# A change to a kernel

A Trainium2 kernel in raw Bass. Each change is traced through the code before it is run; then its result is given, and at the end why.

## The inputs

From the reference program:

~~~python
D_MODEL = 1024
BATCH = 1
SEQ = 256
DEPTH = 2
PLE_DIM = 256
ROPE_THETA = 10000.0
EPS = 1e-6
NEG_INF = -1e30
HEAD_DIM = 64
A_HEADS = 8
A_KV_GROUPS = 2
A_CMP_LEN = 32
A_CMP_STRIDE = 16
A_CMP_HIDDEN = 256
A_SEL_LEN = 64
A_TOPK = 16
A_WINDOW = 512
A_Q_CHUNK = 128
A_FORCE_BONUS = 1e4
B_HEADS = 8
B_KV_HEADS = 2
B_WINDOW = 128
B_BLOCK = 128
C_HEADS = 8
C_Q_RANK = 256
C_KV_RANK = 256
C_NOPE = 64
C_ROPE = 32
C_V = 64
C_Q_BLOCK = 128
D_FF = int(math.ceil(8 * D_MODEL / 3 / 256)) * 256
A_Q = A_HEADS * HEAD_DIM
A_KV = A_KV_GROUPS * HEAD_DIM
A_GATES = A_HEADS * 3
B_Q = B_HEADS * HEAD_DIM
B_KV = B_KV_HEADS * HEAD_DIM
IN_SIZES = (A_Q, A_KV, A_KV, A_KV, A_KV, A_KV, A_KV, A_GATES, B_Q, B_KV, B_KV, C_Q_RANK, C_KV_RANK, C_ROPE)
IN_COLS = sum(IN_SIZES)
A_OUT = A_HEADS * HEAD_DIM
B_OUT = B_HEADS * HEAD_DIM
C_OUT = C_HEADS * C_V
MEM_LEN = 256
CONV_WIDTH = 4
SSD_D_INNER = D_MODEL
SSD_HEAD_DIM = 64
SSD_HEADS = SSD_D_INNER // SSD_HEAD_DIM
SSD_GROUPS = 2
def setup_inputs(seed=0):
    out = dict(first_inputs(seed))
    for name, value in second_inputs(seed + 1).items():
        if name != "x":
            out[name + "_2"] = value
    return out
def setup_inputs(seed=0):
    import zlib
    import numpy as np
    out = dict(_drawn_inputs(seed))
    spreads = {}
    factors = {'a_cmp_pos_k': 5.27,
     'b_sinks': 5.005,
     'c_q_norm': 5.286,
     'c_kv_norm': 3.265,
     'ple_norm': 3.438,
     'norm_xattn_2': 8.0,
     'norm_mem_2': 8.0,
     'norm_ffn_2': 7.651,
     'norm_final_2': 8.698,
     'ssd_conv_b_2': 3.256,
     'ssd_norm_2': 4.419,
     'ml_conv_b_2': 4.407,
     'ml_i_bias_2': 64.0,
     'ml_norm_2': 7.428,
     'hgrn_lb_logits_2': 8.0,
     'hgrn_norm_2': 6.205}
    for name, (base, spread) in spreads.items():
        noise = np.random.default_rng([zlib.crc32(name.encode()), seed]).standard_normal(out[name].shape)
        drawn = base * np.exp(spread * noise) if base else spread * noise
        out[name] = __import__('jax').numpy.asarray(drawn.astype(out[name].dtype))
    for name, factor in factors.items():
        out[name] = (out[name] * factor).astype(out[name].dtype)
    return out
~~~

## The kernel

This version passes the check below. Parts that the changes do not touch are left out, as marked.

~~~python
from contextlib import ExitStack, contextmanager
import numpy as np
import concourse.bass as bass
from concourse import mybir
F32 = mybir.dt.float32
F32R = mybir.dt.float32r
I32 = mybir.dt.int32
U32 = mybir.dt.uint32
ALU = mybir.AluOpType
ACT = mybir.ActivationFunctionType
AX = mybir.AxisListType.X
P = 128
# ... lines 13 to 19 left out
HD = 64
# ... lines 21 to 34 left out
    at, out = 0, {}
# ... lines 36 to 65 left out
        self.eng, self.sem, self.n = eng, sem, 0
# ... lines 67 to 79 left out
class Split:
    HIGH_SLOTS = 3
    def __init__(self, k, ph, start, without=0):
        self.k, self.ph = k, ph
        self.first, self.last = ph.first_chunk, k.next_chunk - without
# ... lines 85 to 110 left out
    def parts(self, v, block):
        cols = slice(block % CHUNK_BLOCKS * BLK, (block % CHUNK_BLOCKS + 1) * BLK)
# ... lines 113 to 129 left out
    def sem(self, what):
        if what not in self.sems:
            self.sems[what] = self.kern.nc.alloc_semaphore(name=f"{self.name}_{what}_{self.kern.n_phases}")
        return self.sems[what]
# ... lines 134 to 143 left out
class Kernel:
    def __init__(self, nc, dram, stack):
# ... lines 146 to 159 left out
        self.ident = sb("ident", [P, P])
# ... lines 161 to 174 left out
        self.ps = stack.enter_context(nc.psum_tensor("ps", [P, 8, BLK], F32))
# ... lines 176 to 185 left out
    def at(self, start, *shape):
        n = int(np.prod(shape))
        assert start + n <= ARENA, (start, shape)
        view = self.arena[:, start:start + n]
        if len(shape) > 1:
            names = "abcde"[:len(shape)]
            view = view.rearrange(f"p ({' '.join(names)}) -> p {' '.join(names)}",
                                  **{c: s for c, s in zip(names[1:], shape[1:])})
        return view, -(-(start + n) // 8) * 8
# ... lines 195 to 251 left out
    def linear_tok(self, pe, ph, lin, xT, widths=None, split=None):
        self._linear(pe, ph, lin, xT, False, widths, split)
    def linear_T(self, pe, ph, lin, xT, split=None):
# ... lines 255 to 289 left out
    def take(self, eng, ph, lin, n, release=True):
# ... lines 291 to 297 left out
    def transposes(self, pe, ph, name, groups, banks):
        for i, group in enumerate(groups):
            if i >= len(banks):
                pe.wait_ge(ph.sem(f"{name}_copied"), i - len(banks) + 1)
            for src, col in group:
                p, f = src.shape[0], int(np.prod(src.shape[1:]))
                last = pe.transpose(self.ps[0:f, banks[i % len(banks)], col:col + p], src, self.ident[0:p, 0:p])
# ... lines 305 to 308 left out
    def rstd_vector_before(self, dve, ph, link, ss, ms, width, tag=""):
        ins = dve.tensor_scalar(ms, ss, 1.0 / width, EPS, ALU.mult, ALU.add)
        ins.then_inc(ph.sem("mean_ready" + tag), 1)
    def rstd_scalar(self, act, ph, link, ms, y, tag="", turn=1):
        act.wait_ge(ph.sem("mean_ready" + tag), turn)
        act.activation(y, ms, ACT.Sqrt).then_inc(ph.sem("rough_ready" + tag), 1)
    def rstd_vector_after(self, dve, ph, link, ms, y, t, tag="", turn=1):
# ... lines 316 to 324 left out
def norm_phase(k, name, src, gain, dst, loads=None, out_tok=None, source=None, scratch=0, parts=None):
    with k.phase(name) as ph:
# ... lines 327 to 332 left out
        with k.engines(ph) as block:
# ... lines 334 to 342 left out
            def _(act):
# ... lines 344 to 348 left out
                if parts is not None:
                    for i in range(len(jobs)):
                        act.wait_ge(ph.sem("gained"), i + 1)
                        tiles = slice(2 * i, 2 * i + 2)
                        act.activation(parts[0][:, tiles, :], dst[:, tiles, :], ACT.Copy).then_inc(ph.sem("high"), 1)
            @block.vector
            def _(dve):
# ... lines 356 to 367 left out
                def low(i):
                    dve.wait_ge(ph.sem("high"), i + 1)
                    tiles = slice(2 * i, 2 * i + 2)
                    dve.tensor_tensor(parts[1][:, tiles, :], dst[:, tiles, :], parts[0][:, tiles, :].bitcast(F32), ALU.subtract)
                for i in range(len(jobs)):
                    bank = k.turned(dve, ph, "h", i, banks)
                    dve.tensor_tensor(dst[:, 2 * i:2 * i + 2, :], bank.rearrange("p (a t) -> p a t", a=2),
# ... lines 375 to 387 left out
def constants_phase(k):
    with k.phase("constants") as ph:
# ... lines 390 to 399 left out
        with k.engines(ph) as block:
# ... lines 401 to 409 left out
            def _(pool):
                link = Chain(pool, ph.sem("pool_chain"))
                for tile, value in ((k.ident, 0.0), (k.ones, 1.0), (k.causal, 0.0), (k.band, 0.0),
# ... lines 413 to 419 left out
                select(k.ident[:], ALU.not_equal, 1.0, 0, [[-1, P]], 1)
# ... lines 421 to 518 left out
def project_phase(k, z):
    with k.phase("project") as ph:
# ... lines 521 to 527 left out
        with k.engines(ph) as block:
# ... lines 529 to 549 left out
            def _(dve):
# ... lines 551 to 570 left out
                for i in range(7):
                    bank = k.turned(dve, ph, "heads", i, [6, 7])
# ... lines 573 to 575 left out
                    dve.tensor_copy(dst.rearrange("p a t -> p (a t)"), bank[:, 0:n]
# ... lines 577 to 598 left out
def latent_phase(k, z):
    with k.phase("latent") as ph:
# ... lines 601 to 608 left out
        with k.engines(ph) as block:
# ... lines 610 to 644 left out
            def _(dve):
                link = Chain(dve, ph.sem("dve_chain"))
                for g in range(2):
                    steps = z.kvcT[:, g, :].rearrange("p (n s) -> p s n", s=16)
                    for a in range(2):
                        for kv in range(2):
                            rows, at = slice(HD * kv, HD * kv + HD), (2 * kv + g) * N_CMP
# ... lines 652 to 659 left out
                for i in range(2):
                    bank = k.turned(dve, ph, "latents", i, [4, 5])
                    gain = k.p1(("cq_norm", "ckv_norm")[i])
                    dve.tensor_tensor(z.cT[:, 2 * i:2 * i + 2, :], bank.rearrange("p (a t) -> p a t", a=2),
# ... lines 664 to 692 left out
                for i in range(8):
                    bank = k.turned(dve, ph, "c", i, [4, 5])
                    dst = (z.qcT if i < 4 else z.kcT)[0:96, 2 * (i % 4):2 * (i % 4) + 2, :]
                    dve.tensor_copy(dst.rearrange("p a t -> p (a t)"), bank[0:96, :]).then_inc(ph.sem("c_copied"), 1)
            @block.tensor
            def _(pe):
# ... lines 699 to 716 left out
                for j in range(2):
                    last = pe.transpose(k.ps[:, 7, j * n4:(j + 1) * n4], hid[:, j * P:(j + 1) * P], k.ident[0:n4, 0:n4])
# ... lines 719 to 743 left out
def attention_phase(k, name, batches, probs, probsT, sums, nmax, out_banks):
    nb = len(batches)
    with k.phase(name) as ph:
# ... lines 747 to 750 left out
        with k.engines(ph) as block:
            @block.tensor
            def _(pe):
                def scores(b):
                    bt = batches[b]
                    if b >= 2:
                        pe.wait_ge(ph.sem("scores_masked"), b - 1)
                    for h in range(4):
                        for c in range(bt.contract):
                            last = pe.matmul(scores_ps(b)[:, h, 0:bt.n_keys], bt.q(h, c), bt.key(h, c),
                                             start=(c == 0), stop=(c == bt.contract - 1))
                    last.then_inc(ph.sem("scores_ready"), 1)
                def turn(b):
# ... lines 764 to 767 left out
                    for i, (k0, n) in enumerate(bt.key_tiles):
                        for h in range(4):
                            last = pe.transpose(k.ps[0:n, 4 + i, h * P:(h + 1) * P], probs[:, b % 3, h, k0:k0 + n], k.ident[:])
# ... lines 771 to 786 left out
                scores(0)
                scores(1)
                for b in range(nb):
                    if b + 2 < nb:
                        scores(b + 2)
# ... lines 792 to 1026 left out
def first_layer(k):
# ... lines 1028 to 1036 left out
    for g in range(2):
        rows = slice(HD * g, HD * g + HD)
        for m in range(MT):
            toks = slice(m * P, (m + 1) * P)
# ... lines 1041 to 1043 left out
            heads = slice(4 * g, 4 * g + 4)
            q_a = lambda h, c, rows=rows, toks=toks: z.qaT[rows, h, toks]
            q_b = lambda h, c, rows=rows, toks=toks: z.qbT[rows, h, toks]
            q_c = lambda h, c, g=g, toks=toks: z.qcT[0:96, 4 * g + h, toks]
            keys = lambda i, n=n_keys, rows=rows: (lambda h, c: z.keysT[rows, i, 0:n])
            vals = lambda i, g=g: (lambda h, kt, j: z.values[:, kt, 2 * i + g, :])
            outs = [z.oT[rows, i, :, toks] for i in range(3)]
# ... lines 1051 to 1162 left out
def ssd_phase(k, z):
    with k.phase("ssd") as ph:
# ... lines 1165 to 1185 left out
        with k.engines(ph) as block:
# ... lines 1187 to 1190 left out
            def _(act):
# ... lines 1192 to 1198 left out
                for i in range(4):
                    bank = k.turned(act, ph, "x", i, [6, 7])
                    m, j = i // 2, i % 2
                    act.activation(xs[:, m, 8 * j:8 * j + 8, :].rearrange("p a b -> p (a b)"), bank, ACT.Copy
                                   ).then_inc(ph.sem("x_copied"), 1)
                bank = k.turned(act, ph, "x", 4, [6, 7])
                act.activation(bmat.rearrange("p a b -> p (a b)"), bank[:, 0:G * N], ACT.Copy).then_inc(ph.sem("x_copied"), 1)
# ... lines 1206 to 1244 left out
                    if c == 1:
                        dve.wait_ge(ph.sem("diag_done"), 1)
                    rows = k.ps[:, 0:4, :].rearrange("p a (h l) -> p (a h) l", l=P)
                    link(dve.tensor_tensor(decay, rows, bc(k.upper_add[:].unsqueeze(1), [P, 16, P]), ALU.add))
                    dve.sem_inc(ph.sem("decay_masked"), 1)
                    dve.wait_ge(ph.sem("decay_exp"), c + 1)
                    dve.wait_ge(ph.sem("cb_done"), c + 1)
                    for g in range(G):
                        part = decay[:, 8 * g:8 * g + 8, :]
                        link(dve.tensor_tensor(part, bc(k.ps[:, 5, g * P:(g + 1) * P].unsqueeze(1), [P, 8, P]), part, ALU.mult))
                    dve.sem_inc(ph.sem("mixing_ready"), 1)
                    if c == 0:
                        late = ya[:, 1]
                        link(dve.tensor_tensor(late, xdt[:, 0], bc(dend.unsqueeze(2), [P, 16, HP]), ALU.mult))
                        dve.sem_inc(ph.sem("late_ready"), 1)
                        dve.wait_ge(ph.sem("states_done"), 1)
                        link(dve.tensor_copy(states, k.ps[:, 0:2, :]))
                        dve.sem_inc(ph.sem("states_ready"), 1)
                    dve.wait_ge(ph.sem("diag_done"), c + 1)
                    out = z.ya[:, c]
                    link(dve.tensor_tensor(ya[:, c], xs[:, c], bc(d_skip.unsqueeze(2), [P, 16, HP]), ALU.mult))
                    link(dve.tensor_tensor(out, k.ps[:, 6:8, :].rearrange("p a b -> p (a b)"), out, ALU.add))
                    dve.sem_inc(ph.sem("diag_taken"), 1)
                    if c == 1:
                        for g in range(G):
                            dve.wait_ge(ph.sem("carried_done"), 1)
                            link(dve.tensor_tensor(yoff.rearrange("p (h d) -> p h d", h=8),
                                                   k.ps[:, 2 + g, :].rearrange("p (h d) -> p h d", h=8),
                                                   bc(ecs[:, 8 * g:8 * g + 8].unsqueeze(2), [P, 8, HP]), ALU.mult))
                            half = z.ya[:, 1, g * 512:(g + 1) * 512]
                            link(dve.tensor_tensor(half, half, yoff, ALU.add))
                link(dve.tensor_tensor(z.ya, z.ya, z.z, ALU.mult))
                dve.sem_inc(ph.sem("y_ready"), 1)
                dve.wait_ge(ph.sem("squares_summed"), 1)
                k.rstd_vector_before(dve, ph, link, ss, ms, 512)
                k.rstd_vector_after(dve, ph, link, ms, y, t)
                link(dve.tensor_tensor(z.ya.rearrange("p m (g d) -> p m g d", g=2), z.ya.rearrange("p m (g d) -> p m g d", g=2),
                                       bc(y.rearrange("p (m g) -> p m g", m=MT).unsqueeze(3), [P, MT, 2, 512]), ALU.mult))
            @block.tensor
            def _(pe):
                k.transposes(pe, ph, "x", jobs, [6, 7])
                pe.wait_ge(ph.sem("dta_ready"), 1)
                for c in range(MT):
                    pe.matmul(k.ps[:, 4, 16 * c:16 * c + 16], k.upper[:], dta[:, c, :], start=True, stop=True)
                pe.matmul(k.ps[:, 4, 32:48], k.ones[:], dta[:, 0, :], start=True, stop=True).then_inc(ph.sem("cumsum_done"), 1)
                for c in range(MT):
                    if c == 1:
                        pe.wait_ge(ph.sem("states_ready"), 1)
                    for h in range(16):
                        last = pe.matmul(k.ps[:, h // 4, (h % 4) * P:(h % 4 + 1) * P], bc(dta[:, c, h:h + 1], [P, P]),
                                         k.upper[:], start=True, stop=True)
                    last.then_inc(ph.sem("rows_done"), 1)
                    for g in range(G):
                        last = pe.matmul(k.ps[:, 5, g * P:(g + 1) * P], z.xcT[:, 8 + g, c * P:(c + 1) * P],
                                         z.xcT[:, 10 + g, c * P:(c + 1) * P], start=True, stop=True)
                    last.then_inc(ph.sem("cb_done"), 1)
                    pe.wait_ge(ph.sem("mixing_ready"), c + 1)
                    if c == 1:
                        pe.wait_ge(ph.sem("diag_taken"), 1)
                    for h in range(16):
                        last = pe.matmul(k.ps[:, 6 + h // 8, (h % 8) * HP:(h % 8 + 1) * HP], decay[:, h, :], xdt[:, c, h, :],
                                         start=True, stop=True)
                    last.then_inc(ph.sem("diag_done"), 1)
                    if c == 0:
                        pe.wait_ge(ph.sem("late_ready"), 1)
                        for g in range(G):
                            last = pe.matmul(k.ps[:, g, :], bmat[:, g, :], z.ya[:, 1, g * 512:(g + 1) * 512], start=True, stop=True)
                        last.then_inc(ph.sem("states_done"), 1)
                    else:
                        for g in range(G):
                            last = pe.matmul(k.ps[:, 2 + g, :], z.xcT[:, 10 + g, P:2 * P], states[:, g, :], start=True, stop=True)
                        last.then_inc(ph.sem("carried_done"), 1)
def mlstm_phase(k, z):
    with k.phase("mlstm") as ph:
        H, DH = 4, 256
        lq, lk, lv = (ph.linear(n, grouped=False) for n in ("ml_wq", "ml_wk", "ml_wv"))
        a = z.shared
        qT, a = k.at(a, KT, T)
        kT, a = k.at(a, KT, T)
        v, a = k.at(a, MT, H, DH + 1)
# ... lines 1325 to 1331 stand in the diff
        it, logf, bcum, r, mt, at_, emt, rb = (st(i).rearrange("p (m h) -> p m h", m=MT) for i in range(8))
        tmp, mintra, bend, rmax, m_prev, wt, den, bmt = (st(8 + i) for i in range(8))
        tmp2 = tmp.rearrange("p (m h) -> p m h", m=MT)
        ss, ms, y, t = (st(16 + i) for i in range(4))
        bias = k.p2("small_bias")[:, 16:24]
        w = lambda lin: k.ring[:, lin.chunk0 % SLOTS, :].rearrange("p (h a e) -> p h a e", h=H, a=2)
        xc = z.xcT[:, XBC_T:20, :]
        with k.engines(ph) as block:
            @block.sync
            def _(sp):
                k.load_ahead(sp, ph)
            @block.scalar
            def _(act):
                link = Chain(act, ph.sem("act_chain"))
                act.wait_ge(ph.sem("neg_abs_ready"), 1)
                link(act.activation(tmp2, tmp2, ACT.Exp))
                link(act.activation(tmp2, tmp2, ACT.Ln, bias=1.0))
                act.sem_inc(ph.sem("log_ready"), 1)
                for i in range(4):
                    act.wait_ge(ph.sem("qk_done"), i + 1)
                    dst = (qT if i < 2 else kT)[:, 4 * (i % 2):4 * (i % 2) + 4, :].rearrange("p a t -> p (a t)")
                    act.activation(dst, k.ps[:, 2 * (i % 2):2 * (i % 2) + 2, :].rearrange("p a b -> p (a b)"), ACT.Copy,
                                   scale=1.0 if i < 2 else DH ** -0.5).then_inc(ph.sem("qk_copied"), 1)
                for i in range(2):
                    act.wait_ge(ph.sem("v_done"), i + 1)
                    act.activation(v[:, i, :, 0:DH], k.ps[:, 2 * i:2 * i + 2, :].rearrange("p a (h d) -> p (a h) d", h=2), ACT.Copy
                                   ).then_inc(ph.sem("v_copied"), 1)
                act.wait_ge(ph.sem("weights_arg"), 1)
                act.activation(wt[:, 0:H], wt[:, 0:H], ACT.Exp).then_inc(ph.sem("weights_exp"), 1)
                act.wait_ge(ph.sem("steady"), 1)
# ... lines 1362 to 1371 stand in the diff
                for i in range(2 * H):
                    c, h = divmod(i, H)
                    link(act.activation(num[:, 0:DH], z.yb[:, c, h * DH:(h + 1) * DH], ACT.Square, accum_out=ss[:, i:i + 1]))
                act.sem_inc(ph.sem("squares_summed"), 1)
                k.rstd_scalar(act, ph, link, ms, y)
            @block.gpsimd
            def _(pool):
                pool.memset(v[:, :, :, DH:DH + 1], 1.0).then_inc(ph.sem("ones_column"), 1)
            @block.vector
            def _(dve):
                link = Chain(dve, ph.sem("dve_chain"))
                link(dve.tensor_tensor(it, z.small[:, :, 16:20], bc(bias[:, 0:4].unsqueeze(1), [P, MT, H]), ALU.add))
                link(dve.tensor_tensor(logf, z.small[:, :, 20:24], bc(bias[:, 4:8].unsqueeze(1), [P, MT, H]), ALU.add))
                link(dve.tensor_scalar(tmp2, logf, -1.0, None, ALU.mult))
                dve.tensor_tensor(tmp2, tmp2, logf, ALU.min).then_inc(ph.sem("neg_abs_ready"), 1)
                link(dve.tensor_scalar(logf, logf, 0.0, None, ALU.min))
                dve.wait_ge(ph.sem("log_ready"), 1)
                link(dve.tensor_tensor(logf, logf, tmp2, ALU.subtract))
                dve.sem_inc(ph.sem("logf_ready"), 1)
                dve.wait_ge(ph.sem("cumsum_done"), 1)
                link(dve.tensor_copy(bcum, k.ps[:, 4, 0:8].rearrange("p (m h) -> p m h", m=MT)))
                link(dve.tensor_copy(bend[:, 0:H], k.ps[:, 4, 8:12]))
                link(dve.tensor_tensor(r, it, bcum, ALU.subtract))
                dve.sem_inc(ph.sem("r_ready"), 1)
                dve.wait_ge(ph.sem("rows_done"), 1)
                rows = [k.ps[:, 4 + c, :].rearrange("p (h s) -> p h s", h=H) for c in range(MT)]
                link(dve.tensor_reduce(rmax[:, 0:H], rows[0], AX, ALU.max))
                link(dve.tensor_scalar(rmax[:, 0:H], rmax[:, 0:H], 0.0, None, ALU.max))
                link(dve.tensor_tensor(wt[:, 0:H], r[:, 0, :], rmax[:, 0:H], ALU.subtract))
                dve.sem_inc(ph.sem("weights_arg"), 1)
                link(dve.memset(m_prev[:, 0:H], 0.0))
                link(dve.tensor_tensor(m_prev[:, H:2 * H], bend[:, 0:H], rmax[:, 0:H], ALU.add))
                for i in range(2 * H):
                    c, h = divmod(i, H)
                    link(dve.tensor_tensor(num[:, 0:P], rows[c][:, h, :], k.causal[:, P:2 * P], ALU.add))
                    link(dve.tensor_reduce(mintra[:, i:i + 1], num[:, 0:P], AX, ALU.max))
                b8, m8, a8 = st(2), st(4), st(5)
                link(dve.tensor_tensor(mintra, mintra, m_prev, ALU.max))
                link(dve.tensor_tensor(m8, mintra, b8, ALU.add))
                link(dve.tensor_tensor(bmt, b8, m8, ALU.subtract))
                link(dve.tensor_tensor(a8, bmt, m_prev, ALU.add))
                dve.sem_inc(ph.sem("steady"), 1)
                dve.wait_ge(ph.sem("weights_exp"), 1)
                dve.wait_ge(ph.sem("k_done"), 1)
                link(dve.tensor_scalar(wt[:, 0:H], wt[:, 0:H], DH ** -0.5, None, ALU.mult))
                link(dve.tensor_tensor(kw, k.ps[:, 0:2, :].rearrange("p a (h d) -> p (a h) d", h=2),
                                       bc(wt[:, 0:H].unsqueeze(2), [P, H, DH]), ALU.mult))
                dve.sem_inc(ph.sem("kw_ready"), 1)
                dve.wait_ge(ph.sem("steady_exp"), 1)
# ... lines 1421 to 1446 stand in the diff
                k.rstd_vector_after(dve, ph, link, ms, y, t)
                link(dve.tensor_tensor(z.yb, z.yb, z.og, ALU.mult))
                heads = z.yb.rearrange("p m (h d) -> p m h d", h=H)
                link(dve.tensor_tensor(heads, heads, bc(y.rearrange("p (m h) -> p m h", m=MT).unsqueeze(3), [P, MT, H, DH]), ALU.mult))
            @block.tensor
            def _(pe):
                for i in range(4):
                    lin = lq if i < 2 else lk
                    if i % 2 == 0:
                        k.wait_chunk(pe, lin.chunk0)
                    if i >= 2:
                        pe.wait_ge(ph.sem("qk_copied"), i - 1)
                    for f in range(4):
                        h, e = divmod(4 * (i % 2) + f, 2)
                        for d in range(2):
                            last = pe.matmul(k.ps[:, 2 * (i % 2) + f // 2, (f % 2) * T:(f % 2 + 1) * T],
                                             w(lin)[:, h, d, e * P:(e + 1) * P], xc[:, 2 * h + d, :], start=(d == 0), stop=(d == 1))
                    last.then_inc(ph.sem("qk_done"), 1)
                pe.wait_ge(ph.sem("logf_ready"), 1)
                for c in range(MT):
                    pe.matmul(k.ps[:, 4, 4 * c:4 * c + 4], k.upper[:], logf[:, c, :], start=True, stop=True)
                pe.matmul(k.ps[:, 4, 8:12], k.ones[:], logf[:, 0, :], start=True, stop=True).then_inc(ph.sem("cumsum_done"), 1)
                pe.wait_ge(ph.sem("qk_copied"), 4)
                pe.sem_inc(k.ring_free[lq.chunk0 % SLOTS], 1)
                k.wait_chunk(pe, lv.chunk0)
                for c in range(MT):
                    for h in range(H):
                        for d in range(2):
                            last = pe.matmul(k.ps[:, 2 * c + h // 2, (h % 2) * DH:(h % 2 + 1) * DH],
                                             z.xmT[:, 2 * h + d, 3 + c * P:3 + (c + 1) * P], w(lv)[:, h, d, :], start=(d == 0), stop=(d == 1))
                    last.then_inc(ph.sem("v_done"), 1)
                pe.wait_ge(ph.sem("r_ready"), 1)
                for c in range(MT):
                    for h in range(H):
                        last = pe.matmul(k.ps[:, 4 + c, h * P:(h + 1) * P], bc(r[:, c, h:h + 1], [P, P]), k.ident[:], start=True, stop=True)
                last.then_inc(ph.sem("rows_done"), 1)
                pe.wait_ge(ph.sem("v_copied"), 2)
                pe.sem_inc(k.ring_free[lv.chunk0 % SLOTS], 1)
                for h in range(H):
                    for d in range(2):
                        last = pe.matmul(k.ps[:, h // 2, (h % 2) * DH:(h % 2 + 1) * DH], xc[:, 2 * h + d, 0:P], w(lk)[:, h, d, :],
                                         start=(d == 0), stop=(d == 1))
                last.then_inc(ph.sem("k_done"), 1)
                pe.wait_ge(ph.sem("kw_ready"), 1)
                pe.sem_inc(k.ring_free[lk.chunk0 % SLOTS], 1)
                pe.wait_ge(ph.sem("ones_column"), 1)
                for j in range(8):
                    if j >= 2:
                        pe.wait_ge(ph.sem("state_copied"), j - 1)
                    h, d = divmod(j, 2)
# ... lines 1497 to 1514 stand in the diff
                        for d in range(2):
                            pe.matmul(k.ps[:, 1, 0:DH + 1], qT[:, 2 * h + d, toks], state[:, h, d, :], start=(d == 0), stop=(d == 1))
                    pe.wait_ge(ph.sem("qkT_ready"), i + 1)
                    pe.matmul(k.ps[:, 0, 0:DH + 1], qkT, v[:, c, h, :], start=True, stop=True).then_inc(ph.sem("out_done"), 1)
def mixer_out_phase(k, name, sources, gains, lin_name, at, spare):
    with k.phase(name) as ph:
        lin = ph.linear(lin_name)
        mixT, _ = k.at(at, KT * len(sources), T)
        mix_low, _ = k.at_parts(at, KT * len(sources), T)
        mix_high, a = k.at_parts(spare, KT * len(sources), T)
        split = Split(k, ph, a)
        jobs = [j for s in sources for j in feature_groups(s, 0, KT)]
        banks = [4, 5, 6, 7]
        with k.engines(ph) as block:
            @block.sync
            def _(sp):
                k.load_ahead(sp, ph)
            @block.tensor
            def _(pe):
                k.transposes(pe, ph, "mix", jobs, banks)
                pe.wait_ge(ph.sem("mix_low"), len(jobs))
                k.linear_tok(pe, ph, lin, (mix_high, mix_low), split=split)
            @block.scalar
            def _(act):
                for i in range(len(jobs)):
                    act.wait_ge(ph.sem("mix_copied"), i + 1)
                    act.activation(mix_high[:, 2 * i:2 * i + 2, :], mixT[:, 2 * i:2 * i + 2, :], ACT.Copy).then_inc(ph.sem("mix_high"), 1)
                split.high_for(act, lin, 1)
            @block.vector
            def _(dve):
                def low(i):
                    dve.wait_ge(ph.sem("mix_high"), i + 1)
                    part = slice(2 * i, 2 * i + 2)
                    dve.tensor_tensor(mix_low[:, part, :], mixT[:, part, :], mix_high[:, part, :].bitcast(F32), ALU.subtract
                                      ).then_inc(ph.sem("mix_low"), 1)
                for i in range(len(jobs)):
                    bank = k.turned(dve, ph, "mix", i, banks)
                    dst = mixT[:, 2 * i:2 * i + 2, :]
                    src = bank.rearrange("p (a t) -> p a t", a=2)
                    gain = gains[i // 4]
                    if gain is None:
                        ins = dve.tensor_copy(dst, src)
                    else:
                        ins = dve.tensor_tensor(dst, src, bc(gain[:, 2 * (i % 4):2 * (i % 4) + 2].unsqueeze(2), [P, 2, T]), ALU.mult)
                    ins.then_inc(ph.sem("mix_copied"), 1)
                    if i >= 1:
                        low(i - 1)
                low(len(jobs) - 1)
                add_to_x(k, dve, ph, lin, split)
class TilesOdd:
    def __init__(self, k):
        a = 0
        self.h_parts = (k.at_parts(a, KT, T)[0], k.hT_low)
        self.y, a = k.at(a, MT, D)
        self.v, a = k.at(a, MT, D)
        self.gate, a = k.at(a, MT, D)
        self.mixer = a
        self.fT, a = k.at(a, KT, T)
        self.kT, a = k.at(a, KT, T)
        self.qT, a = k.at(a, KT, T)
        self.e1, a = k.at(a, KT, T)
        self.e2, a = k.at(a, KT, T)
        self.reset, a = k.at(a, KT * T)
        self.lb, a = k.at(a, KT)
        self.oml, a = k.at(a, KT)
        self.t1, a = k.at(a, KT)
        self.t2, a = k.at(a, KT)
        shared = a
        self.in_end = a
        self.att, a = k.at(shared, 8, P)
        self.kd, a = k.at(a, MT, 8, P)
        self.state, a = k.at(a, 2, 8, P)
        self.adec, a = k.at(a, 8, 4)
def odd_in_phase(k, z):
    with k.phase("odd_in") as ph:
        lf, lq, lv, lg = (ph.linear(n) for n in ("hgrn_f", "hgrn_q", "hgrn_v", "hgrn_g"))
        logits = k.p2("lb_logits", DEPTH)
        e = z.e1
        parts = z.h_parts
        split = Split(k, ph, z.in_end)
        with k.engines(ph) as block:
            @block.sync
            def _(sp):
                k.load_ahead(sp, ph)
            @block.tensor
            def _(pe):
                k.linear_T(pe, ph, lf, parts, split)
# ... lines 1602 to 1611 left out
            def _(act):
# ... lines 1613 to 1630 left out
                for n in range(2):
                    split.high_for(act, lq, n)
                    pair, free = k.take(act, ph, lq, n)
                    act.activation(z.qT[:, 4 * n:4 * n + 4, :].rearrange("p a t -> p (a t)"), pair.rearrange("p a b -> p (a b)"), ACT.Silu
# ... lines 1635 to 1644 left out
            def _(dve):
# ... lines 1646 to 1661 left out
                link(dve.tensor_tensor(z.kT, e, z.fT, ALU.mult))
                dve.sem_inc(ph.sem("f_sigmoid"), 1)
                link(dve.tensor_tensor(z.kT, z.kT, bc(z.oml.unsqueeze(2), [P, KT, T]), ALU.mult))
# ... lines 1665 to 1670 left out
def hgrn_phase(k, z):
    with k.phase("hgrn") as ph:
# ... lines 1673 to 1676 left out
        kT = z.kT.rearrange("p h (c l) -> p (h c) l", l=HD)
# ... lines 1678 to 1681 left out
        with k.engines(ph) as block:
# ... lines 1683 to 1686 left out
            def _(dve):
# ... lines 1688 to 1691 left out
                link(dve.tensor_tensor(e1, e1, kT, ALU.mult))
# ... lines 1693 to 1696 left out
                link(dve.tensor_tensor(qg, qg, z.qT, ALU.mult))
                link(dve.tensor_tensor(z.qT, z.qT, z.e2, ALU.mult))
                link(dve.tensor_tensor(z.kT, z.kT, z.fT, ALU.mult))
# ... lines 1700 to 1711 left out
                for c in range(1, 4):
                    dve.wait_ge(ph.sem("local_done"), c)
                    new, old = z.state[:, c % 2], z.state[:, (c + 1) % 2]
# ... lines 1715 to 1724 left out
                    rows = slice(HD * (c % 2), HD * (c % 2) + HD)
# ... lines 1726 to 1736 left out
            def _(act):
# ... lines 1738 to 1747 left out
                for i in range(4):
                    bank = k.turned(act, ph, "kd", i, [4, 5])
                    act.activation(z.kd[:, i // 2, 4 * (i % 2):4 * (i % 2) + 4, :].rearrange("p a b -> p (a b)"), bank, ACT.Copy
                                   ).then_inc(ph.sem("kd_copied"), 1)
                act.wait_ge(ph.sem("y_ready"), 1)
                for i in range(16):
                    m, h = divmod(i, 8)
# ... lines 1755 to 1760 left out
            def _(pe):
# ... lines 1762 to 1764 left out
                for m in range(MT):
                    toks = slice(m * P, (m + 1) * P)
                    if m == 1:
                        pe.wait_ge(ph.sem("att_masked"), 1)
                    for h in range(8):
                        last = pe.matmul(k.ps[:, h // 4, (h % 4) * P:(h % 4 + 1) * P], z.kT[:, h, toks], z.qT[:, h, toks], start=True, stop=True)
# ... lines 1771 to 1779 left out
                for c in range(3):
                    rows, m = slice(HD * (c % 2), HD * (c % 2) + HD), c // 2
# ... lines 1782 to 1789 left out
                    out = slice(HD * (n % 2), HD * (n % 2) + HD)
                    for h in range(8):
                        last = pe.matmul(k.ps[out, 4 + h // 4, (h % 4) * P:(h % 4 + 1) * P], qg[:, h, n * HD:(n + 1) * HD], z.state[:, n % 2, h, :],
                                         start=True, stop=True)
                    last.then_inc(ph.sem("carried_done"), 1)
def cross_attention(k, layer):
# ... lines 1796 to 1798 left out
    qT, a = k.at(a, KT, T)
    kT, a = k.at(a, KT, T)
# ... lines 1801 to 1810 left out
    norm_phase(k, "norm_mem", qT.rearrange("p a t -> p (a t)").rearrange("p (m d) -> p m d", m=MT), k.p2("norm_mem"), memT,
               source=k.dram["mem"], scratch=a, parts=(mem_high, mem_low))
    with k.phase("xa_in") as ph:
        lq, lk, lv = (ph.linear(n) for n in ("xa_q", "xa_k", "xa_v"))
        split = Split(k, ph, a)
        with k.engines(ph) as block:
# ... lines 1817 to 1825 left out
            def _(act):
                for lin, dst in ((lq, qT), (lk, kT)):
# ... lines 1828 to 1840 left out
    for m in range(MT):
        toks = slice(m * P, (m + 1) * P)
        batches.append(Batch(lambda h, c, toks=toks: qT[:, 2 * h + c, toks], lambda h, c: kT[:, 2 * h + c, :],
                             lambda h, kt, j: v[:, kt, h * T + j * P:h * T + (j + 1) * P], T, T ** -0.5, oT[:, :, toks],
# ... lines 1845 to 1865 left out
class Peer:
    def __init__(self, k):
# ... lines 1868 to 1884 left out
        self.qT, a = k.at(a, 16, T)
# ... lines 1886 to 1888 left out
        self.scores = [self.scores0, self.scores1]
# ... lines 1890 to 1892 left out
        for values, to, at in jobs:
            link.note(dve.max(to[:, 0:8], values))
        link.sync()
        for values, to, at in jobs:
            link.note(dve.max_index(at[:, 0:8], to[:, 0:8], values))
        link.sync()
        for values, to, at in jobs:
            link.note(dve.match_replace(values, to[:, 0:8], values, -3e38))
        link.sync()
        for values, to, at in jobs:
            link.note(dve.max(to[:, 8:16], values))
        link.sync()
        for values, to, at in jobs:
            link.note(dve.max_index(at[:, 8:16], to[:, 8:16], values))
        link.sync()
    def keys(self, dve, link, m, which):
        self.top16(dve, link, [(self.scores[m][:, hp, :], self.best[:, m, hp, :], self.raw[:, hp, :]) for hp in which])
# ... lines 1910 to 1934 left out
    def finish(self, dve, ph, link, m):
        slots = slice(m * SLOTS_PER_TOKEN, (m + 1) * SLOTS_PER_TOKEN)
        link.note(dve.scalar_tensor_tensor(out=self.index[:, slots], in0=self.part[:, 0], scalar=float(PE_KEYS), in1=self.part[:, 1],
                                           op0=ALU.mult, op1=ALU.add))
# ... lines 1939 to 1960 left out
def peer(k, layer):
# ... lines 1962 to 1964 left out
    with k.phase("peer_route") as ph:
        lq, sub = ph.linear("peer_q"), ph.linear("subkeys", grouped=False)
        split = Split(k, ph, z.route_end, without=1)
        with k.engines(ph) as block:
# ... lines 1969 to 1976 left out
            def _(pe):
# ... lines 1978 to 1981 left out
                for m in range(MT):
                    for hp in range(16):
                        last = pe.matmul(k.ps[:, 4 * m + hp // 4, (hp % 4) * P:(hp % 4 + 1) * P], z.qT[:, hp, m * P:(m + 1) * P],
                                         keys[:, hp * P:(hp + 1) * P], start=True, stop=True)
                    last.then_inc(ph.sem("scores_done"), 1)
            @block.scalar
            def _(act):
                link = Chain(act, ph.sem("act_chain"))
                for n in range(4):
                    split.high_for(act, lq, n)
                    pair, free = k.take(act, ph, lq, n)
                    link(act.activation(z.qT[:, 4 * n:4 * n + 4, :].rearrange("p a t -> p (a t)"), pair.rearrange("p a b -> p (a b)"), ACT.Copy))
                    act.sem_inc(free, 1)
                    act.sem_inc(ph.sem("queries_ready"), 1)
                for m in range(MT):
                    act.wait_ge(ph.sem("scores_done"), m + 1)
                    act.activation(z.scores[m].rearrange("p a b -> p (a b)"), k.ps[:, 4 * m:4 * m + 4, :].rearrange("p a b -> p (a b)"), ACT.Copy
# ... lines 1999 to 2128 left out
    both = np.stack([gate.reshape(D, FF_T // 2, 256), up.reshape(D, FF_T // 2, 256)], axis=2).reshape(D, -1)
# ... lines 2130 to 2198 left out
~~~

## The check

Each version is built for the chip and then run in the instruction-level simulator with its race detector on. The run must end, and the outputs must be finite and agree with the reference within bounds. A version can fail by a data race, a semaphore race, a deadlock, NaN or inf, wrong values, a read of memory that it has not written, or a refusal by the build. The simulator fills memory that was never written with NaN and refuses most reads of bytes that still belong to an earlier tile.

## Change 1, to the kernel above

~~~diff
--- before.py
+++ after.py
@@ -1325,7 +1325,7 @@
         kw, a = k.at(a, H, DH)
         state, a = k.at(a, H, 2, DH + 1)
         g, a = k.at(a, 2, P)
-        qk, a = k.at(a, P)
+        qk, a = k.at(a, 2, P)
         qkT, a = k.at(a, P)
         num, a = k.at(a, DH + 1)
         st = lambda i, n=8: k.stat[:, i // 8, 8 * (i % 8):8 * (i % 8) + n]
@@ -1362,10 +1362,13 @@
                 link(act.activation(at_, at_, ACT.Exp))
                 link(act.activation(emt, mt, ACT.Exp, scale=-1.0))
                 act.sem_inc(ph.sem("steady_exp"), 1)
-                for i in range(2 * H):
-                    c, h = divmod(i, H)
+                def exp_of(i):
                     act.wait_ge(ph.sem("g_ready"), i + 1)
                     act.activation(g[:, i % 2, :], g[:, i % 2, :], ACT.Exp, bias=bmt[:, i:i + 1]).then_inc(ph.sem("g_exp"), 1)
+                exp_of(0)
+                for i in range(2 * H):
+                    if i + 1 < 2 * H:
+                        exp_of(i + 1)
                     act.wait_ge(ph.sem("qk_turned"), i + 1)
                     act.activation(qkT, k.ps[:, 6, 0:P], ACT.Copy).then_inc(ph.sem("qkT_ready"), 1)
                 act.wait_ge(ph.sem("hid_ready"), 1)
@@ -1421,26 +1424,34 @@
                 for j in range(8):
                     dve.wait_ge(ph.sem("state_done"), j + 1)
                     dve.tensor_copy(state[:, j // 2, j % 2, :], k.ps[:, 2 * (j % 2), 0:DH + 1]).then_inc(ph.sem("state_copied"), 1)
-                for i in range(2 * H):
+                def mix(i):
                     c, h = divmod(i, H)
-                    if i >= 2:
-                        dve.wait_ge(ph.sem("mixed"), i - 1)
                     link(dve.tensor_tensor(g[:, i % 2, :], rows[c][:, h, :], k.causal[:, P:2 * P], ALU.add))
                     dve.sem_inc(ph.sem("g_ready"), 1)
                     dve.wait_ge(ph.sem("g_exp"), i + 1)
                     dve.wait_ge(ph.sem("scores_done"), i + 1)
-                    dve.tensor_tensor(qk, k.ps[:, 7, 0:P], g[:, i % 2, :], ALU.mult).then_inc(ph.sem("mixed"), 1)
+                    if i >= 2:
+                        dve.wait_ge(ph.sem("qk_turned"), i - 1)
+                    dve.tensor_tensor(qk[:, i % 2], k.ps[:, 7 - 4 * (i % 2), 0:P], g[:, i % 2, :], ALU.mult
+                                      ).then_inc(ph.sem("mixed"), 1)
+                def take_out(i):
+                    c, h = divmod(i, H)
                     dve.wait_ge(ph.sem("out_done"), i + 1)
                     link(dve.tensor_copy(num, k.ps[:, 0, 0:DH + 1]))
                     if c == 1:
                         link(dve.scalar_tensor_tensor(out=num, in0=k.ps[:, 1, 0:DH + 1], scalar=a8[:, i:i + 1], in1=num,
                                                       op0=ALU.mult, op1=ALU.add))
+                    dve.sem_inc(ph.sem("out_taken"), 1)
                     link(dve.tensor_scalar(den[:, i:i + 1], num[:, DH:DH + 1], -1.0, None, ALU.mult))
                     link(dve.tensor_tensor(den[:, i:i + 1], den[:, i:i + 1], num[:, DH:DH + 1], ALU.max))
                     link(dve.tensor_tensor(den[:, i:i + 1], den[:, i:i + 1], st(6)[:, i:i + 1], ALU.max))
                     link(dve.reciprocal(den[:, i:i + 1], den[:, i:i + 1]))
                     link(dve.tensor_scalar(z.yb[:, c, h * DH:(h + 1) * DH], num[:, 0:DH], den[:, i:i + 1], None, ALU.mult))
-                    dve.sem_inc(ph.sem("out_taken"), 1)
+                mix(0)
+                for i in range(2 * H):
+                    if i + 1 < 2 * H:
+                        mix(i + 1)
+                    take_out(i)
                 dve.sem_inc(ph.sem("hid_ready"), 1)
                 dve.wait_ge(ph.sem("squares_summed"), 1)
                 k.rstd_vector_before(dve, ph, link, ss, ms, DH)
@@ -1497,18 +1508,25 @@
                     pe.matmul(k.ps[:, 2 * (j % 2), 0:DH + 1], kw[:, h, d * P:(d + 1) * P], v[:, 0, h, :], start=True, stop=True
                               ).then_inc(ph.sem("state_done"), 1)
                 pe.wait_ge(ph.sem("state_copied"), 8)
+                def scores(i):
+                    c, h = divmod(i, H)
+                    toks = slice(c * P, (c + 1) * P)
+                    if i >= 2:
+                        pe.wait_ge(ph.sem("mixed"), i - 1)
+                    for d in range(2):
+                        last = pe.matmul(k.ps[:, 7 - 4 * (i % 2), 0:P], qT[:, 2 * h + d, toks], kT[:, 2 * h + d, toks],
+                                         start=(d == 0), stop=(d == 1))
+                    last.then_inc(ph.sem("scores_done"), 1)
+                scores(0)
                 for i in range(2 * H):
                     c, h = divmod(i, H)
                     toks = slice(c * P, (c + 1) * P)
-                    if i >= 1:
-                        pe.wait_ge(ph.sem("mixed"), i)
-                    for d in range(2):
-                        last = pe.matmul(k.ps[:, 7, 0:P], qT[:, 2 * h + d, toks], kT[:, 2 * h + d, toks], start=(d == 0), stop=(d == 1))
-                    last.then_inc(ph.sem("scores_done"), 1)
+                    if i + 1 < 2 * H:
+                        scores(i + 1)
                     pe.wait_ge(ph.sem("mixed"), i + 1)
                     if i >= 1:
                         pe.wait_ge(ph.sem("qkT_ready"), i)
-                    pe.transpose(k.ps[:, 6, 0:P], qk, k.ident[:]).then_inc(ph.sem("qk_turned"), 1)
+                    pe.transpose(k.ps[:, 6, 0:P], qk[:, i % 2], k.ident[:]).then_inc(ph.sem("qk_turned"), 1)
                     if i >= 1:
                         pe.wait_ge(ph.sem("out_taken"), i)
                     if c == 1:
~~~

### Trace

1. The hunks in order.
   - Hunk 1: `qk` grows from `[P]` to `[2, P]`; `qkT` and `num` move up.
   - Hunk 2: ACT puts the Exp in `exp_of(i)` and runs it one head ahead of the `qkT` copy (`g`, `g_ready`, `g_exp`, `qk_turned`, `qkT_ready`).
   - Hunk 3: DVE splits into `mix(i)` and `take_out(i)`. The own-engine wait on `mixed` goes, a wait on `qk_turned` comes, scores are read from bank `7 - 4 * (i % 2)`, and `out_taken` is raised earlier.
   - Hunk 4: PE splits out `scores(i)`, one head ahead, into bank 7 (even) or 3 (odd). The wait `mixed >= i` becomes `mixed >= i - 1`, and the transpose reads `qk[:, i % 2]`.

2. Hunk 1, shapes. `k.at(a, 2, P)` gives a [128, 2, 128] view, so `qk[:, i % 2]` is [128, 128], a legal matrix input to the transpose and output for DVE. Growth is 128 floats, 512 bytes per partition. The values of `z.shared` and ARENA are left out, so no total can be formed. `qkT` and `num` are rederived from `a`, so they do not overlap `qk`.

3. Bank 3: is anything still using it when `scores(1)` writes? Its users in this phase are the q/k projections (banks 2 and 3 for odd i) and the v matmuls of c=1 (banks 2 and 3). Their ACT reads raise `qk_copied` to 4 and `v_copied` to 2, and PE waits `pe.wait_ge(ph.sem("v_copied"), 2)` well before. The k matmuls use banks 0 and 1, the state matmuls banks 0 and 2, `rows` banks 4 and 5, the transpose bank 6, the outputs banks 0 and 1. Bank 3 is idle.

4. Reuse of the score banks. `scores(2)` writes bank 7 after `mixed >= 1`, the multiply of head 0 that read bank 7. `scores(3)` writes bank 3 after `mixed >= 2`. `scores(7)` writes bank 3 after `mixed >= 6`, the multiply of head 5. While PE writes one bank, DVE can be reading only the other. In the other direction, DVE waits `scores_done >= i + 1`; that count is raised by the d=1 matmul. The Trainium skill's TensorE page states that matmuls start and complete in program order, so count 1 belongs to head 0 even though heads 0 and 1 can be issued without a wait between.

5. `mixed` increments: can the multiply of head 1 satisfy PE's wait for head 0? `mix(0)` and `mix(1)` now have no `out_done` wait between their multiplies. Both sit on the DVE queue, which the skill's PSUM page calls strict FIFO, so head 0's increment comes first. Moreover, PE's wait `mixed >= 2` needs both.

6. `g` after the removed wait. `mix(2)` writes `g[:, 0]`; the last reader is the multiply of head 0, unlinked. Is that read finished? DVE order is mix(0), mix(1), take_out(0), mix(2). `take_out(0)` waits `out_done >= 1`. That matmul waited `qkT_ready >= 1`, which followed `qk_turned >= 1`, whose transpose waited `mixed >= 1`. The multiply is therefore complete by a semaphore chain. In general take_out(i-2) stands before mix(i) and waits `out_done >= i - 1`, implying `mixed >= i - 1`; for i=7, take_out(5) implies 6. The removed wait is implied. ACT's Exp of i-2 was awaited through `g_exp`.

7. `qk` reuse. The multiply of head 2 writes `qk[:, 0]` after `qk_turned >= 1`, the transpose of head 0. For head 7 it is `qk_turned >= 6`, the transpose of head 5. The PE transpose of head i waits `mixed >= i + 1` before reading. Both directions close.

8. `qkT`, still a single buffer. ACT writes it for head i after `qk_turned >= i + 1`. Has the output matmul of head i-1 read it? Previously mix(i) came after take_out(i-1), so `mixed >= i + 1` implied `out_done >= i`. Now it does not: mix(1) precedes take_out(0), and `mixed >= 2` implies nothing about `out_done`. One remaining chain is PE order: for i=1 PE issues the output matmul of head 0 (reads `qkT`), then `scores(2)`, then the transpose of head 1 with `then_inc(qk_turned)`. The matmul is ahead of the transpose in the program. A transpose is a matmul in transpose mode, and the skill states that MATMULs complete in program order; the pull-ahead of LDWEIGHTS only makes weight reads earlier. When `qk_turned` reaches 2 the read of `qkT` by head 0 is over. The same holds for i=7.

9. Bank 6. The transpose of head i waits `qkT_ready >= i`, the ACT copy of head i-1 out of bank 6. Unchanged and sufficient.

10. Earlier `out_taken`. It follows the linked copy from bank 0 and, for c=1, the linked `scalar_tensor_tensor` from bank 1. The body of `Chain` is left out; its name and use before bare `sem_inc` lines rest on it waiting for the linked instruction, for instance before `g_ready`. The later ops touch only `num`, `den`, `st(6)` and `z.yb` in SBUF. PE writes bank 1 (c=1) and bank 0 only after `out_taken >= i`. At i=4 it waits for 4, raised by take_out(3); take_out(4) reads bank 1 after `out_done >= 5`, and that increment is on the later, bank 0 matmul. `num` is rewritten by take_out(i+1) after linked reads; ACT touches it only after `hid_ready`.

11. Deadlock, first trips.
    - DVE mix(0) raises `g_ready` 1; ACT `exp_of(0)` gives `g_exp` 1; PE gives `scores_done` 1; `mixed` 1.
    - PE has issued scores(1) with no wait. DVE mix(1): `g_ready` 2, ACT `exp_of(1)`, `g_exp` 2, `mixed` 2. PE transposes head 0, ACT copies, `qkT_ready` 1, `out_done` 1.
    - DVE take_out(0), `out_taken` 1. ACT i=1 waits `g_ready` 3, raised by mix(2) directly after take_out(0). PE i=1: scores(2) needs `mixed` 1, met; the transpose needs `mixed` 2 and `qkT_ready` 1, met.
    - mix(2) needs `g_exp` 3, `scores_done` 3 and `qk_turned` 1: all available.

12. Deadlock, middle and last. At i=4 ACT waits `g_ready` 6 from mix(5), which follows take_out(3); that needs `out_done` 4 and hence `qkT_ready` 4, already given in ACT trip 3. mix(5) needs `scores_done` 6 from PE trip 4, whose guard is `mixed` 4, and `qk_turned` 4 from PE trip 3. At i=7 none of the engines calls its look-ahead. PE waits `mixed` 8, from mix(7) run in DVE trip 6; then the transpose, `out_taken` 7, `qkT_ready` 8, `out_done` 8; take_out(7) ends. All counts stop at 8.

13. Values. `rows[c]`, `bmt[:, i]`, `a8[:, i]`, `st(6)[:, i]`, `v[:, c, h]` and the q/k slices use the right i in each function; `rows` in banks 4 and 5 is no longer written. `c` and `toks` are still set in the PE loop for the carried matmuls. Start and stop flags per score group open and close inside one bank, with no other group in banks 3 or 7.

14. Weighing. No place is left with a missing wait, and the wait cycle unwinds. The riskiest access is ACT's write of the single `qkT` while the previous output matmul might still read it; it is closed by `pe.transpose(k.ps[:, 6, 0:P], qk[:, i % 2], ...).then_inc(ph.sem("qk_turned"), 1)` standing after that matmul in PE's in-order stream. The remaining doubt is the 512 bytes against an unseen arena limit. The forecast is that the version passes.

Verdict before the run: it passes the check (chance of passing: 90 in 100).

### Result

The version passed the check.

## Why change 1 passed

A near version failed with a data race:

~~~text
PsumBankConflict: PSUM bank conflict (core 0): DVE READ(ps) and the earlier PE WRITE(ps) both use PSUM bank 7, partitions 0-31, and nothing orders them: the earlier instruction is PE instruction #7140 and engine DVE is only synchronized with PE instructions through #7138.
Prior Instruction I-8394 :  PE Matmult out=[dt.float32@ps_set+3712:[[4096, 128], [1, 128]]] in=[dt.float32@arena_set+18248:[[28600, 128], [1, 128]], dt.float32@arena_set+16200:[[28600, 128], [1, 128]]] start_tensor_calc=False stop_tensor_calc=True tile_size=(128, 128) tile_position=(0, 0)  update:S[mlstm_scores_done_14]++1
[cut]
~~~

From that version to this one (the hunks that bear on the fault; 2 others are left out):

~~~diff
--- before.py
+++ after.py
@@ -1433,13 +1433,12 @@
                     if i >= 2:
                         dve.wait_ge(ph.sem("qk_turned"), i - 1)
-                    dve.tensor_tensor(qk[:, i % 2], k.ps[:, 7, (i % 2) * P:(i % 2 + 1) * P], g[:, i % 2, :], ALU.mult
+                    dve.tensor_tensor(qk[:, i % 2], k.ps[:, 7 - 4 * (i % 2), 0:P], g[:, i % 2, :], ALU.mult
                                       ).then_inc(ph.sem("mixed"), 1)
                 def take_out(i):
                     c, h = divmod(i, H)
-                    bank = 2 * (i % 2)
                     dve.wait_ge(ph.sem("out_done"), i + 1)
-                    link(dve.tensor_copy(num, k.ps[:, bank, 0:DH + 1]))
+                    link(dve.tensor_copy(num, k.ps[:, 0, 0:DH + 1]))
                     if c == 1:
-                        link(dve.scalar_tensor_tensor(out=num, in0=k.ps[:, bank + 1, 0:DH + 1], scalar=a8[:, i:i + 1], in1=num,
+                        link(dve.scalar_tensor_tensor(out=num, in0=k.ps[:, 1, 0:DH + 1], scalar=a8[:, i:i + 1], in1=num,
                                                       op0=ALU.mult, op1=ALU.add))
                     dve.sem_inc(ph.sem("out_taken"), 1)
@@ -1516,5 +1515,5 @@
                         pe.wait_ge(ph.sem("mixed"), i - 1)
                     for d in range(2):
-                        last = pe.matmul(k.ps[:, 7, (i % 2) * P:(i % 2 + 1) * P], qT[:, 2 * h + d, toks], kT[:, 2 * h + d, toks],
+                        last = pe.matmul(k.ps[:, 7 - 4 * (i % 2), 0:P], qT[:, 2 * h + d, toks], kT[:, 2 * h + d, toks],
                                          start=(d == 0), stop=(d == 1))
                     last.then_inc(ph.sem("scores_done"), 1)
~~~

The lookahead makes PE write one head's scores while DVE may still be multiplying the previous head's. No semaphore separates them: `scores(i + 1)` waits only for `mixed` to reach i, which covers head i-1. For heads 0 and 1 there is no wait at all.

What keeps it right is the bank choice `7 - 4 * (i % 2)`. Even heads use bank 7 and odd heads bank 3, in both the matmul and the DVE read. Before a bank is reused, `pe.wait_ge(ph.sem("mixed"), i - 1)` orders the matmul after the multiply two heads back.

The near version put both heads in bank 7, at columns `(i % 2) * P`. The message names a matmul at `ps_set+3712`, and 3712 = 7 * 512 + 128, so it is the odd half. It has `start_tensor_calc=False stop_tensor_calc=True` and raises `mlstm_scores_done`. DVE was ordered only through #7138, two short of #7140. That fits head 0's last matmul and head 1's two, so the pair is likely `scores(1)` against the multiply in `mix(0)`.

The columns are disjoint, but the bank is the same. The message states the rule, and the Trainium skill's PSUM page agrees: guard by bank and quadrant, not by address.

The trace in hindsight. The forecast was right. Step 4 decided it: the score banks alternate and `mixed` guards each reuse; step 3 showed bank 3 idle. Steps 6 and 8 also hold: `out_done` replaces the removed `mixed` wait, and PE program order protects the single `qkT`. Step 14 ranked `qkT` as the riskiest access, while the near run broke at the score bank that step 4 had already closed. Step 10 rested on the left-out body of `Chain`, and step 2 left the arena total open. The pass settles both for the build and simulator; a chip run is not run.

To carry over. When a change lets PE write the next item's scores while DVE still reads the current ones, check that the two lie in different PSUM banks (or quadrants), since disjoint columns of one bank still collide, and that a wait guards each bank's reuse.
